# A change to a kernel

A Trainium2 kernel in Tile. Each change is traced through the code before it is run; then its result is given, and at the end why.

## The inputs

From the reference program:

~~~python
D_MODEL = 1024
BATCH = 1
SEQ = 512
DEPTH = 1
N_HEADS = 8
HEAD_DIM = 64
D_ATT = N_HEADS * HEAD_DIM
IDX_HEADS = 8
IDX_DIM = 32
TOPK_MAX = 256
Q_BLOCK = 128
D_RNN = 1024
RNN_BLOCKS = 16
RNN_BW = D_RNN // RNN_BLOCKS
CONV_W = 4
LRU_C = 8.0
D_FF = 2816
EPS = 1e-6
SPLITS = (D_ATT, HEAD_DIM, HEAD_DIM, IDX_HEADS * IDX_DIM, IDX_DIM, IDX_HEADS,
          D_RNN, D_RNN, D_MODEL, D_MODEL)
N_IN = sum(SPLITS)
kernel_name = "hybrid_dsa_rglru_macaron"
_drawn_inputs = setup_inputs
def setup_inputs(seed: int = 0) -> dict:
    key = jax.random.key(seed)
    ks = jax.random.split(key, 24)
    f32 = jnp.float32
    def w(k, shape, fan_in):
        return jax.random.normal(k, shape, f32) * (fan_in ** -0.5)
    def gain(k, shape):
        return 1.0 + 0.01 * jax.random.normal(k, shape, f32)
    u = jax.random.uniform(ks[13], (DEPTH, D_RNN), f32, minval=0.9, maxval=0.999)
    a0 = u ** (1.0 / LRU_C)
    lam = jnp.log(a0) - jnp.log1p(-a0)
    return {
        "x": jax.random.normal(ks[0], (BATCH, SEQ, D_MODEL), f32),
        "ffn1_norm": gain(ks[1], (DEPTH, D_MODEL)),
        "ffn1_wg": w(ks[2], (DEPTH, D_MODEL, D_FF), D_MODEL),
        "ffn1_wu": w(ks[3], (DEPTH, D_MODEL, D_FF), D_MODEL),
        "ffn1_wd": w(ks[4], (DEPTH, D_FF, D_MODEL), D_FF),
        "mix_norm": gain(ks[5], (DEPTH, D_MODEL)),
        "w_in": w(ks[6], (DEPTH, D_MODEL, N_IN), D_MODEL),
        "conv_w": w(ks[7], (DEPTH, CONV_W, D_RNN), CONV_W),
        "conv_b": 0.01 * jax.random.normal(ks[8], (DEPTH, D_RNN), f32),
        "rg_wa": w(ks[9], (DEPTH, RNN_BLOCKS, RNN_BW, RNN_BW), RNN_BW),
        "rg_ba": 0.01 * jax.random.normal(ks[10], (DEPTH, D_RNN), f32),
        "rg_wx": w(ks[11], (DEPTH, RNN_BLOCKS, RNN_BW, RNN_BW), RNN_BW),
        "rg_bx": 0.01 * jax.random.normal(ks[12], (DEPTH, D_RNN), f32),
        "rg_lam": lam,
        "w_att_proj": w(ks[14], (DEPTH, D_ATT, D_MODEL), D_ATT),
        "w_rnn_proj": w(ks[15], (DEPTH, D_RNN, D_MODEL), D_RNN),
        "w_out": w(ks[16], (DEPTH, D_MODEL, D_MODEL), D_MODEL),
        "ffn2_norm": gain(ks[17], (DEPTH, D_MODEL)),
        "ffn2_wg": w(ks[18], (DEPTH, D_MODEL, D_FF), D_MODEL),
        "ffn2_wu": w(ks[19], (DEPTH, D_MODEL, D_FF), D_MODEL),
        "ffn2_wd": w(ks[20], (DEPTH, D_FF, D_MODEL), D_FF),
        "final_norm": gain(ks[21], (D_MODEL,)),
    }
def setup_inputs(seed=0):
    import zlib
    import numpy as np
    out = dict(_drawn_inputs(seed))
    spreads = {}
    factors = {'ffn1_norm': 8.0,
     'mix_norm': 7.183,
     'conv_b': 12.101,
     'rg_ba': 64.0,
     'rg_bx': 64.0,
     'ffn2_norm': 55.463,
     'final_norm': 30.109}
    for name, (base, spread) in spreads.items():
        noise = np.random.default_rng([zlib.crc32(name.encode()), seed]).standard_normal(out[name].shape)
        drawn = base * np.exp(spread * noise) if base else spread * noise
        out[name] = __import__('jax').numpy.asarray(drawn.astype(out[name].dtype))
    for name, factor in factors.items():
        out[name] = (out[name] * factor).astype(out[name].dtype)
    return out
~~~

## The kernel

This version passes the check below. Parts that the changes do not touch are left out, as marked.

~~~python
from contextlib import ExitStack
import numpy as np
import concourse.bass as bass
import concourse.tile as tile
from concourse import mybir
from concourse._compat import with_exitstack
from concourse.masks import make_identity
F32 = mybir.dt.float32
F32R = mybir.dt.float32r
AF = mybir.ActivationFunctionType
ALU = mybir.AluOpType
P = 128
S = 512
D = 1024
KD = D // P
DFF = 2816
KF = DFF // P
NH = 8
HD = 64
TOPK = 128
QB = 128
NQ = S // QB
EPS = 1e-6
NEG = -3.0e38
TAKEN = -3.4e38
SPLIT = -3.2e38
ENGINES = {mybir.EngineType.PE, mybir.EngineType.DVE, mybir.EngineType.Activation, mybir.EngineType.Pool, mybir.EngineType.SP}
CHUNKS = ((0, 7), (7, 14), (14, 22))
EARLY, LATE, SLACK, HEADS = 0.3, 1.0, 0.0, 3
FD, FA = 1.08, 1.0
LEAD = 1
SLACKI = 2.5
GROUP = 4
AS = 3
HI, LO = 0.0, 2.0
SLOTS = 44
QLAG = 10.0
WARM = 8
GATES, SIDE = 1, (1, 2)
V_G1, V_GM, V_G2, V_GF = 0, 8, 16, 24
V_CW, V_CB, V_BA, V_BX, V_LAM = 32, 64, 72, 80, 88
NV = 96
class Plan:
    HOP = 0.15
    def __init__(self):
        self.clear()
    def clear(self):
        self.time = dict.fromkeys(("PE", "DVE", "ACT", "POOL", "SP", "DMA"), 0.0)
        self.ready, self.read, self.table = {}, {}, None
        self.live = {}
    def engine(self, which, engine):
        return Planned(self, which, engine)
    def add(self, which, cost, outs, ins):
        start = self.time[which]
        for i in ins:
            start = max(start, self.ready.get(i.name, -1.0) + self.HOP)
        for o in outs:
            start = max(start, self.ready.get(o.name, -1.0), self.read.get(o.name, -1.0))
        end = self.time[which] = start + cost
        for i in ins:
            self.read[i.name] = max(end, self.read.get(i.name, 0.0))
        for o in outs:
            self.ready[o.name] = end
    def copy(self, out, src):
        size = int(np.prod(out.shape)) * 4
        self.add("SP", 0.65, (), (src,))
        if out.shape[0] == P:
            for n in (self.ready, self.read):
                self.time["SP"] = max(self.time["SP"], n.get(out.name, 0.0))
        self.time["DMA"] = max(self.time["DMA"], self.time["SP"]) + size / 3.4e5
        self.ready[out.name] = self.read[src.name] = self.time["DMA"] + (2.0 if out.shape[0] == P else QLAG)
    def take(self, tag, tile):
        self.live.setdefault(tag, {})[tile.name] = False
        return tile
    def drop(self, *tiles):
        for held in self.live.values():
            for t in tiles:
                if t.name in held:
                    held[t.name] = True
    def free(self, tag, bufs):
        held, now = self.live.setdefault(tag, {}), self.time["PE"]
        for n in [n for n, dropped in held.items() if dropped and self.read.get(n, 0.0) + self.HOP < now]:
            del held[n]
        return bufs - len(held)
class Planned:
    TABLES = {"Exp": "exp", "Tanh": "exp", "Silu": "silu", "Sqrt": "sqrt", "Sigmoid": "sigmoid"}
    def __init__(self, plan, which, engine):
        self.plan, self.which, self.engine = plan, which, engine
# ... lines 89 to 107 left out
    def dma_start(self, out, src):
        self.plan.copy(out, src)
        return self.engine.dma_start(out, src)
    def __getattr__(self, name):
        call = getattr(self.engine, name)
        def emit(*args, **kw):
            given = list(args) + list(kw.values())
            aps = [a for a in given if hasattr(a, "space")]
            outs = aps[:1] + ([kw["accum_out"]] if "accum_out" in kw else [])
            if name == "tensor_tensor_reduce":
                outs.append(args[-1])
            self.plan.add(self.which, self.cost(name, aps, given), outs, aps[1:])
            return call(*args, **kw)
        return emit
@with_exitstack
def hybrid_kernel(ctx, tc, xt, vec, w1u, w1d, wm, wki, wrg, watt, wrnn, wout, w2u, w2d, out):
    nc = tc.nc
    plan = Plan()
    V, A = plan.engine("DVE", nc.vector), plan.engine("ACT", nc.scalar)
    G, T = plan.engine("POOL", nc.gpsimd), plan.engine("PE", nc.tensor)
    Q = plan.engine("SP", nc.sync)
    const = ctx.enter_context(tc.tile_pool(name="const", bufs=1))
    resid = ctx.enter_context(tc.tile_pool(name="resid", bufs=1))
    yp = ctx.enter_context(tc.tile_pool(name="yp", bufs=16))
    big = ctx.enter_context(tc.tile_pool(name="big", bufs=SLOTS))
    ptp = ctx.enter_context(tc.tile_pool(name="ptp", bufs=1))
    raw = ctx.enter_context(tc.tile_pool(name="raw", bufs=3))
    wsp = ctx.enter_context(tc.tile_pool(name="wsp", bufs=3))
    tmp = ctx.enter_context(tc.tile_pool(name="tmp", bufs=4))
    patt = ctx.enter_context(tc.tile_pool(name="patt", bufs=3))
    small = ctx.enter_context(tc.tile_pool(name="small", bufs=4))
    psp = ctx.enter_context(tc.tile_pool(name="psp", bufs=4, space=bass.MemoryType.PSUM))
    f = lambda ap: ap.bitcast(F32)
    cnt = [0]
    def nm(s):
        cnt[0] += 1
        return f"{s}_{cnt[0]}"
    def slot(dt=F32, name="s"):
        return plan.take("slot", big.tile([P, S], dt, tag="slot", name=nm(name)))
    def work(name="t", cols=S):
        return tmp.tile([P, cols], F32, tag="tmp", name=nm(name))
    def awork(name="a"):
        return patt.tile([P, S], F32, tag="att", name=nm(name))
    def psum(tag="mm"):
        return psp.tile([P, S], F32, tag=tag, name=nm(tag))
    def psaux():
        return psum("aux")
    vt = const.tile([P, NV], F32, name="vt")
    x = [resid.tile([P, S], F32, name=f"x{k}") for k in range(KD)]
    ident = const.tile([P, P], F32, name="ident")
    mean = const.tile([P, P], F32, name="mean")
    epst = const.tile([P, 1], F32, name="epst")
    acc = resid.tile([P, S], F32, name="acc")
    rstd = resid.tile([P, S], F32, name="rstd")
    def col(base, k):
        return vt[:, base + k:base + k + 1]
    WMAX = KD * P
    pool_lo = [False]
    def wtiles(cols):
        r = raw.tile([P, WMAX], F32, tag="raw", name=nm("wr"))[:, :cols]
        h = wsp.tile([P, WMAX], F32R, tag="wh", name=nm("wh"))[:, :cols]
        l = wsp.tile([P, WMAX], F32R, tag="wl", name=nm("wl"))[:, :cols]
        return r, h, l
    def wsplit(r, h, l):
        n, t = h.shape[1] / 1e3, plan.time
        if not pool_lo[0] or t["ACT"] + n / 1.2 < t["DVE"] + n / 1.92 + HI:
            A.activation(h, r, AF.Copy)
        else:
            V.tensor_copy(h, r)
        if not pool_lo[0] or t["DVE"] + n / 0.96 + LO < t["POOL"] + n * 2.25:
            V.tensor_sub(l, r, f(h))
        else:
            G.tensor_sub(l, r, f(h))
    def wload(src, cols):
        r, h, l = wtiles(cols)
        Q.dma_start(r, src)
        wsplit(r, h, l)
        return h, l
    def mm3(ps, w, c, y, start, stop):
        h, l = w
        yh, yl = y
        T.matmul(ps, h[:, c], yh, start=start, stop=False)
        T.matmul(ps, h[:, c], yl, start=False, stop=False)
        T.matmul(ps, l[:, c], yh, start=False, stop=stop)
    def gemm(ps, w, ys, ks, first=True, last=True, m=P):
        n = len(ks)
        for i, k in enumerate(ks):
            mm3(ps, w, slice(i * m, (i + 1) * m), ys[k], first and i == 0, last and i == n - 1)
    def split(src, h, l):
        A.activation(h, src, AF.Copy)
        V.tensor_sub(l, src, f(h))
    def square(k, sq, E):
        if E is A:
            A.activation(sq, x[k], AF.Square)
        else:
            E.tensor_mul(sq, x[k], x[k])
    def norm_tile(k, g, E=A):
        if k == 0:
            square(k, acc, E)
        else:
            sq = work("sq")
            square(k, sq, E)
            V.tensor_add(acc, acc, sq)
        yh = yp.tile([P, S], F32R, tag="y", name=nm("yh"))
        yl = yp.tile([P, S], F32R, tag="y", name=nm("yl"))
        A.activation(yh, x[k], AF.Copy, scale=col(g, k))
        V.scalar_tensor_tensor(yl, x[k], col(g, k), f(yh), op0=ALU.mult, op1=ALU.subtract)
        return yh, yl
    def waits(which, *tiles, aux=0, att=0, slots=0, key=None):
        return which, tiles, aux, att, slots, key
    def norm_steps(*sums, blocks=range(NQ)):
        pc, n = psaux(), len(blocks)
        for i, a in enumerate(sums):
            if i:
                yield waits("PE", a)
            for j, b in enumerate(blocks):
                T.matmul(pc[:, j * QB:(j + 1) * QB], a[:, b * QB:(b + 1) * QB], mean, start=i + j == 0,
                         stop=i == len(sums) - 1 and j == n - 1)
        yield waits("ACT", pc)
        sd = small.tile([P, NQ], F32, tag="st", name=nm("sd"))[:, :n]
        A.activation(sd, pc.rearrange("p (b c) -> p b c", c=QB)[:, :n, 0], AF.Sqrt, bias=epst)
        yield waits("DVE", sd)
        rs = small.tile([P, NQ], F32, tag="m8", name=nm("rs"))[:, :n]
        V.reciprocal(rs, sd)
        yield waits("PE", rs)
        pb = psaux()[:, :n * QB]
        for j in range(n):
            T.transpose(pb[:, j * QB:(j + 1) * QB], rs[:, j:j + 1].to_broadcast([P, P]), ident)
        yield waits("ACT", pb)
        A.activation(rstd[:, blocks[0] * QB:(blocks[-1] + 1) * QB], pb, AF.Copy)
    def norm_rest(steps):
        for _ in steps:
            pass
    def ffn_act(pg, pu):
        tg, tu = work("tg"), work("tu")
        V.tensor_mul(tg, pg, rstd)
        A.activation(tg, tg, AF.Silu)
        V.tensor_mul(tu, pu, rstd)
        V.tensor_mul(tu, tu, tg)
        hh, hl = slot(F32R, "hh"), slot(F32R, "hl")
        split(tu, hh, hl)
        return hh, hl
    def ffn_up(y, wu, n0, hs):
        for n in range(n0, KF):
            tag = ("aux", "mm")[n % 2]
            pg, pu = psum(tag), psum(tag)
            gemm(pg, wload(wu[n, 0], KD * P), y, range(KD))
            if n == 0:
                norm = norm_steps(acc)
                for _ in range(3):
                    next(norm)
            gemm(pu, wload(wu[n, 1], KD * P), y, range(KD))
            if n == 0:
                norm_rest(norm)
            hs.append(ffn_act(pg, pu))
    def ffn_down(hs, wd, done, tiles=KD):
        for n in range(tiles):
            po = psum(("mm", "aux")[n % 2])
            for a, b in CHUNKS:
                w = wload(wd[n, :, a * P:b * P], (b - a) * P)
                gemm(po, w, hs, range(a, b), first=a == 0, last=b == KF)
            V.scalar_tensor_tensor(x[n], po, 0.5, x[n], op0=ALU.mult, op1=ALU.add)
            done(n)
# ... lines 271 to 276 left out
    WS = [wtiles(KD * P) for _ in range(3)]
    WP = [psum() for _ in range(3)]
# ... lines 279 to 281 left out
    warm = small.tile([P, 1], F32, tag="st", name="warm")
    A.activation(warm, epst, AF.Silu)
    CH = 2
# ... lines 285 to 300 left out
    norm = norm_steps(acc)
# ... lines 302 to 312 left out
    cc = const.tile([P, 8], F32, name="cc")
    lam = vt[:, V_LAM:V_LAM + 8]
    A.activation(z, lam, AF.Abs)
    A.activation(e, z, AF.Exp, scale=-1.0)
    V.tensor_scalar(z, e, 2.0, None, op0=ALU.add)
# ... lines 318 to 326 left out
    V.scalar_tensor_tensor(cc, cc, 2.0, z, op0=ALU.mult, op1=ALU.add)
    V.tensor_scalar(cc, cc, -8.0, None, op0=ALU.mult)
    hb = vt[:, V_BX:V_BX + 8]
    V.tensor_scalar(hb, hb, 0.5, None, op0=ALU.mult)
    rgw = {}
    def gate_weights(t):
        yield waits("PE", slots=2)
        r, w = slot(F32, "gr")[:, :2 * P], slot(F32R, "gw")
        h, l = w[:, :2 * P], w[:, 2 * P:3 * P]
        Q.dma_start(r, wrg[t])
        yield waits("ACT", r)
        A.activation(h, r, AF.Copy)
        for b in range(2):
            o, c = slice(b * 64, (b + 1) * 64), slice(b * P, (b + 1) * P)
            G.tensor_sub(l[o, :], r[o, c], f(h[o, c]))
        plan.drop(r)
        rgw[t] = h, l
    plan.clear()
    follow = []
    AM, ready = {}, set()
    def aux():
        return plan.take("aux", psaux())
    def att(name):
        return plan.take("att", awork(name))
    def due(item, slack=None):
        if item[0] is None:
            return True
        which, tiles, na, nt, ns, key = item[0]
        now = plan.time["PE"]
        if which == "SP":
            item[0] = None
            return False
        if key and key not in ready:
            return False
        if na > plan.free("aux", 4) or nt > plan.free("att", 3) or ns > plan.free("slot", SLOTS):
            return False
        if slack is not None and which != "PE" and plan.time[which] > now + slack * (1 + (which == "ACT") * AS):
            return False
        margin = EARLY if which != "PE" else -LATE
        return all(plan.ready.get(t.name, 0.0) + plan.HOP <= now + margin for t in tiles)
    def advance(items, item):
        try:
            item[0] = next(item[1])
            return True
        except StopIteration:
            items.remove(item)
            return False
    found = []
    def masks():
        first = slot(F32, "am")
        G.memset(first[:, :QB], 0.0)
        G.affine_select(out=first[:, :QB], in_=first[:, :QB], pattern=[[-1, QB]], base=0,
                        channel_multiplier=1, compare_op=ALU.is_ge, fill=-NEG)
# ... lines 380 to 382 left out
        for n in range(len(steps) + 4):
            if n >= 4:
# ... lines 385 to 397 left out
                if h == 7:
                    G.affine_select(out=am[:, nk - QB:nk], in_=am[:, nk - QB:nk], pattern=[[-1, QB]], base=0,
                                    channel_multiplier=1, compare_op=ALU.is_ge, fill=NEG)
                    AM.setdefault(0, first)
                    found.append((qb, am))
                    if qb == 1:
                        active.append([None, top_keys(), 0, SLACK])
            if 2 <= n < len(steps) + 2:
                qb, h = steps[n - 2]
# ... lines 407 to 421 left out
    def top_keys():
        for _ in range(1, NQ):
            while not found:
                yield waits("SP")
            qb, am = found.pop(0)
            nk = (qb + 1) * QB
            yield waits("DVE", am)
            for r in range(TOPK // 8):
                m8 = small.tile([P, 8], F32, tag="m8", name=nm("m8"))
                V.max(m8, am[:, :nk])
                V.match_replace(am[:, :nk], m8, am[:, :nk], TAKEN)
                yield waits("DVE")
            V.tensor_scalar(am[:, :nk], am[:, :nk], SPLIT, -NEG, op0=ALU.is_gt, op1=ALU.mult)
            AM[qb] = am
            yield waits("DVE")
    def head(qb, half, j, out, before):
        am = AM[qb]
        nk = (qb + 1) * QB
        nw = max(nk, 2 * QB)
        qs = slice(qb * QB, (qb + 1) * QB)
        h = half * 4 + j
        KH, KL = KV
# ... lines 444 to 450 left out
        st = small.tile([P, 4], F32, tag="st", name=nm("st"))
# ... lines 452 to 471 left out
        if not out:
            out["n"] = 0
            for k in ("pth", "ptl"):
                out[k] = ptp.tile([P, NQ * S], F32R, tag=k, name=nm(k)).rearrange("p (b c) -> p b c", c=S)
# ... lines 476 to 506 left out
        for item in list(follow):
# ... lines 508 to 521 left out
    def idle():
        plan.time["PE"] += 3 * S / 2.4e3
        idles.append(1)
        assert len(idles) < 500, [(i[0], i[1]) for i in follow + active]
        tick()
    idles = []
    jobs = []
    def dense(src, n, ys, then, m=P, before=None):
        jobs.append((src, n, ys, then, m) + ((before,) if before else ()))
    def run_jobs():
        raws, ws = [], []
        def fetch():
            if len(raws) < len(jobs):
                src, n, _, _, m = jobs[len(raws)][:5]
                t = wtiles(KD * P)
                Q.dma_start(t[0][:, :n * m], src)
                raws.append(t)
        def prepare():
            if len(ws) < len(jobs):
                n, m = jobs[len(ws)][1], jobs[len(ws)][4]
                r, h, l = raws[len(ws)]
                if m == P:
                    wsplit(r[:, :n * P], h[:, :n * P], l[:, :n * P])
                else:
                    v = lambda t, w: t[:, :n * w].rearrange("p (k c) -> p k c", c=w)
                    rv, hv = v(r, m), v(h, P)
                    A.activation(hv[:, :, 0:m], rv, AF.Copy)
                    A.activation(hv[:, :, m:64], rv[:, :, 0:64 - m], AF.Copy)
                    V.tensor_sub(hv[:, :, 64:64 + m], rv, f(hv[:, :, 0:m]))
                ws.append((h, l))
        for n in range(3):
            fetch()
        for n in range(2):
            prepare()
            fetch()
        for i, (src, n, ys, then, m, *starts) in enumerate(jobs):
            follow.extend([None, start()] for start in starts)
            ps = psum()
            for k in range(n):
                if m == P:
                    mm3(ps, ws[i], slice(k * P, (k + 1) * P), ys[k], k == 0, k == n - 1)
                else:
                    if k:
                        T.matmul(ps[:m, :], ws[i][0][:, k * P:k * P + m], ys[k][1], start=False, stop=False)
                    T.matmul(ps[:64 + m, :], ws[i][0][:, k * P:k * P + 64 + m], ys[k][0], start=k == 0, stop=k == n - 1)
                    if not k:
                        T.matmul(ps[:m, :], ws[i][0][:, k * P:k * P + m], ys[k][1], start=False, stop=False)
                if k == 1:
                    prepare()
                    fetch()
                if k == n - 1:
                    ws[i] = None
                    follow.append([waits("DVE", ps), then(ps)])
                tick()
        while follow:
            idle()
    wi = const.tile([P, NQ * 8], F32, name="wi")
    KI = slot(F32R, "KI")
    QI = []
    for k in ("pth", "ptl"):
        q = ptp.tile([P, NQ * S], F32R, tag=k, name=nm("QI"))
        QI.extend(q[:, j * S:(j + 1) * S] for j in range(4))
    KV, VV, QS = [], [], []
    gates, ATT, rnn, hrec, RN, SGR, SGA, M, MS, y2 = [], [], [], [], [], [], [], [], [], []
    def index_key(ps):
        yield waits("DVE", rstd)
        kw, kl = work("kw"), work("kl")
        V.tensor_mul(kl[:40, :], ps[64:104, :], rstd[64:104, :])
        V.tensor_mul(kw[:40, :], ps[:40, :], rstd[:40, :])
        V.tensor_add(kw[:40, :], kw[:40, :], kl[:40, :])
        yield waits("PE", kw, aux=1)
        pw = aux()
        for b in range(NQ):
            T.transpose(pw[:, b * 8:(b + 1) * 8], kw[32:40, b * QB:(b + 1) * QB], ident[32:40, 32:40])
        for g in range(2):
            A.activation(KI[32 * g:32 * g + 32, :], kw[0:32, :], AF.Copy)
        yield waits("DVE", KI, pw)
        for g in range(2, 4):
            V.tensor_sub(KI[32 * g:32 * g + 32, :], kw[0:32, :], f(KI[0:32, :]))
        V.tensor_scalar(wi, pw[:, :NQ * 8], 8 ** -0.5, 32 ** -0.5, op0=ALU.mult, op1=ALU.mult)
        ready.add("KI")
        plan.drop(pw)
    def index_query(t):
        def then(ps):
            if t == 0:
                yield from norm_steps(acc)
            yield waits("DVE", rstd)
            qf = work("qf")
            V.tensor_mul(qf, ps, rstd)
            yield waits("ACT", qf, slots=2)
            qh, ql = slot(F32R, "qih"), slot(F32R, "qil")
            A.activation(qh, qf, AF.Copy)
            yield waits("DVE", qh)
            V.tensor_sub(ql, qf, f(qh))
            for j in range(4):
                q = QI[4 * t + j]
                for g, src in enumerate((qh, ql, qh, ql)):
                    yield waits("PE", src)
                    Q.dma_start(f(q[32 * g:32 * g + 32, :]), f(src[32 * j:32 * j + 32, :]))
                    yield waits("SP")
                ready.add(4 * t + j + 1)
            plan.drop(qh, ql)
        return then
    def key_value(ps):
        kv = work("kv")
        V.tensor_mul(kv, ps, rstd)
        yield waits("PE", kv, aux=1, slots=3)
        KH, KL = slot(F32R, "KH"), slot(F32R, "KL")
        KV.extend((KH, KL))
        VV.append(slot(F32R, "VV"))
        pv = aux()
        for b in range(NQ):
            T.transpose(pv[:, b * 64:(b + 1) * 64], kv[64:128, b * QB:(b + 1) * QB], ident[64:128, 64:128])
        for o in (slice(0, 64), slice(64, 128)):
            A.activation(KH[o, :], kv[0:64, :], AF.Copy)
        yield waits("ACT", pv)
        vvv = VV[0].rearrange("p (b c) -> p b c", c=P)
        pvv = pv[:, :4 * 64].rearrange("p (b c) -> p b c", c=64)
        A.activation(vvv[:, :, 0:64], pvv, AF.Copy)
        for o in (slice(0, 64), slice(64, 128)):
            V.tensor_sub(KL[o, :], kv[0:64, :], f(KH[0:64, :]))
        yield waits("DVE", VV[0])
        V.tensor_sub(vvv[:, :, 64:128], pvv, f(vvv[:, :, 0:64]))
        plan.drop(pv)
    def query(t):
        def then(ps):
            qf = work("qf")
            V.scalar_tensor_tensor(qf, ps, -1.0, rstd, op0=ALU.mult, op1=ALU.mult)
            yield waits("ACT", qf, slots=2)
            QS.extend(slot(F32R, "QS") for _ in range(2))
            o = (slice(0, 64), slice(64, 128))
            for j in range(2):
                A.activation(QS[2 * t + j][o[j], :], qf[o[j], :], AF.Copy)
            yield waits("DVE", QS[2 * t + 1])
            for j in range(2):
                V.tensor_sub(QS[2 * t + j][o[1 - j], :], qf[o[j], :], f(QS[2 * t + j][o[j], :]))
            if t == 3:
                yield waits("DVE", slots=4)
                for _ in range(4):
                    ATT.append(slot(F32, "ATT"))
                ready.add("QS")
        return then
    def recurrent(t):
        o = slice(0, 64), slice(64, P)
        def then(ps):
            yield waits("DVE", ps, slots=1)
            xp = work("xp")
            V.tensor_mul(xp, ps, rstd)
            xc = slot(F32, "xc")
            V.tensor_scalar(xc, xp, col(V_CW + 24, t), col(V_CB, t), op0=ALU.mult, op1=ALU.add)
            yield waits("DVE", xc)
            for j in range(3):
                V.scalar_tensor_tensor(xc[:, 3 - j:], xp[:, :S - 3 + j], col(V_CW + 8 * j, t), xc[:, 3 - j:],
                                       op0=ALU.mult, op1=ALU.add)
            yield waits("ACT", xc, slots=2)
            xs = [slot(F32R, "xs") for _ in range(2)]
            for b in range(2):
                A.activation(xs[b][o[b], :], xc[o[b], :], AF.Copy)
            yield waits("DVE", xs[1])
            for b in range(2):
                V.tensor_sub(xs[b][o[1 - b], :], xc[o[b], :], f(xs[b][o[b], :]))
            while t not in rgw:
                yield waits("SP")
            yield waits("PE", xs[1], rgw[t][1])
            pgs = []
            h, l = rgw.pop(t)
            for b in range(2):
                pg = psum()
                T.matmul(pg, h[:, b * P:(b + 1) * P], xs[b], start=True, stop=False)
                T.matmul(pg, l[o[b], :], xs[b][o[b], :], start=False, stop=True)
                pgs.append(pg)
            plan.drop(h, *xs)
            yield waits("ACT", *pgs, slots=2)
            r, i = slot(F32, "r"), slot(F32, "i")
            for b in range(2):
                A.activation(i[o[b], :], pgs[b][o[1 - b], :], AF.Tanh, scale=0.5, bias=hb[o[1 - b], t:t + 1])
            fn = AF.Identity if t % GROUP < GROUP - 1 else AF.Sigmoid
            for b in range(2):
                A.activation(r[o[b], :], pgs[b][o[b], :], fn, bias=vt[o[b], V_BA + t:V_BA + t + 1])
            G.tensor_scalar(i, i, 0.5, 0.5, op0=ALU.mult, op1=ALU.add)
            G.tensor_mul(i, i, xc)
            gates.append((t, r, i, xc))
            if t % GROUP < GROUP - 1:
                return
# ... lines 706 to 708 left out
                A.activation(r, r, AF.Sigmoid)
            ths = []
            for t_, r, _, _ in group:
                yield waits("ACT", r, slots=1)
                c = cc[:, t_:t_ + 1]
                th = slot(F32, "th")
                A.activation(th, r, AF.Tanh, scale=c)
                A.activation(r, r, AF.Exp, scale=c)
                a2 = work("a2")
                A.activation(a2, r, AF.Square)
                yield waits("DVE", a2)
                V.scalar_tensor_tensor(th, a2, 1.0, th, op0=ALU.add, op1=ALU.mult)
                ths.append(th)
            yield waits("ACT", th)
            for th in ths:
                A.activation(th, th, AF.Sqrt, scale=-1.0)
            for th, (_, r, i, xc) in zip(ths, group):
                yield waits("DVE", i, th)
                V.tensor_mul(i, i, th)
                V.tensor_tensor_scan(xc, r, i, 0.0, ALU.mult, ALU.add)
                plan.drop(r, i, th)
                hrec.append(xc)
        return then
    GK = (2 / np.pi) ** 0.5
    def gelu_gate(t):
        def then(ps):
            yield waits("DVE", ps, slots=1)
            ge = slot(F32, "ge")
            V.tensor_mul(ge, ps, rstd)
            yield waits("ACT", ge)
            gu = work("gu")
            A.activation(gu, ge, AF.Square)
            yield waits("POOL", gu)
            G.tensor_scalar(gu, gu, 0.044715, 1.0, op0=ALU.mult, op1=ALU.add)
            G.tensor_mul(gu, gu, ge)
            yield waits("ACT", gu)
            A.activation(gu, gu, AF.Tanh, scale=GK)
            yield waits("DVE", gu)
            V.scalar_tensor_tensor(ge, gu, 1.0, ge, op0=ALU.add, op1=ALU.mult)
            while len(hrec) <= t:
                yield waits("SP")
            yield waits("DVE", hrec[t])
            V.scalar_tensor_tensor(ge, ge, 0.5, hrec[t], op0=ALU.mult, op1=ALU.mult)
            plan.drop(hrec[t])
            rnn.append(ge)
            if t < KD - 1:
                return
            for ge in rnn:
                yield waits("ACT", ge, slots=2)
                rh, rl = slot(F32R, "rh"), slot(F32R, "rl")
                A.activation(rh, ge, AF.Copy)
                yield waits("DVE", rh)
                V.tensor_sub(rl, ge, f(rh))
                plan.drop(ge)
                RN.append((rh, rl))
        return then
    def merge_gate(SG):
        def then(ps):
            yield from gate(ps, SG)
        return then
    def gate(ps, SG):
        yield waits("DVE", ps, slots=1)
        sg = slot(F32, "sg")
        SG.append(sg)
        V.tensor_mul(sg, ps, rstd)
        yield waits("ACT", sg)
        A.activation(sg, sg, AF.Tanh, scale=0.5)
    def merge_rnn(ps):
        m = SGR.pop(0)
        yield waits("DVE", m)
        V.scalar_tensor_tensor(m, m, 1.0, ps, op0=ALU.add, op1=ALU.mult)
        M.append(m)
        if len(M) == KD:
            for r in RN:
                plan.drop(*r)
    def merge_att(ps):
        sg = SGA.pop(0)
        yield waits("DVE", sg)
        V.scalar_tensor_tensor(sg, sg, 1.0, ps, op0=ALU.add, op1=ALU.mult)
        m = M.pop(0)
        V.tensor_add(sg, sg, m)
        plan.drop(m)
        yield waits("ACT", sg, slots=2)
        mh, ml = slot(F32R, "mh"), slot(F32R, "ml")
        A.activation(mh, sg, AF.Copy)
# ... lines 794 to 797 left out
    def output(t):
        def then(ps):
            V.scalar_tensor_tensor(x[t], ps, 0.5, x[t], op0=ALU.mult, op1=ALU.add)
            yield waits("ACT", x[t])
            y2.append(norm_tile(t, V_G2))
        return then
    class Late:
        def __init__(self, got):
            self.got = got
        def __getitem__(self, k):
            while len(self.got()) <= k:
                idle()
            return self.got()[k]
    AT = []
    def split_attention():
        while active or todo:
            yield waits("SP")
        for at in ATT:
            yield waits("ACT", at, slots=2)
            h, l = slot(F32R, "ath"), slot(F32R, "atl")
            A.activation(h, at, AF.Copy)
            yield waits("DVE", h)
            V.tensor_sub(l, at, f(h))
            plan.drop(at)
            AT.append((h, l))
    def side():
        for t in range(GATES):
            yield wm[31 + t], KD, y, merge_gate(SGR)
        yield wm[4], KD, y, key_value
        for t in range(4):
            yield wm[t], KD, y, query(t)
        for t in range(GATES, KD):
            yield wm[31 + t], KD, y, merge_gate(SGR)
    pool_lo[0] = True
    rest = side()
    for t in range(2):
        dense(wm[5 + t], KD, y, index_query(t))
    dense(wki, KD, y, index_key, m=40)
    for t in range(KD + LEAD):
        if t < KD:
            jobs[-1] += (lambda t=t: gate_weights(t),)
            dense(wm[7 + t], KD, y, recurrent(t))
        if t >= LEAD:
            dense(wm[15 + t - LEAD], KD, y, gelu_gate(t - LEAD))
        if t % SIDE[1] < SIDE[0]:
            dense(*next(rest))
    for job in rest:
        dense(*job)
    for t in range(KD):
        dense(wrnn[t], KD, Late(lambda: RN), merge_rnn)
    for t in range(KD):
        dense(wm[23 + t], KD, y, merge_gate(SGA), before=split_attention if t == 1 else None)
    for t in range(KD):
        dense(watt[t], 4, Late(lambda: AT), merge_att)
    for t in range(KD):
        dense(wout[t], KD, Late(lambda: MS), output(t))
    with tc.manual_schedule(engines=ENGINES):
        run_jobs()
    pool_lo[0] = False
    hs = []
    ffn_up(y2, w2u, 0, hs)
    def done(n):
        sq = acc if n == 0 else work("sq")
        square(n, sq, A)
        if n:
            V.tensor_add(acc, acc, sq)
        if n % 3 == 2:
            G.tensor_scalar(x[n], x[n], col(V_GF, n), 0.0, op0=ALU.mult, op1=ALU.add)
# ... lines 866 to 871 left out
    V.scalar_tensor_tensor(e, po, 0.5, e, op0=ALU.mult, op1=ALU.add)
# ... lines 873 to 878 left out
        steps.append(norm_steps(acc, last, blocks=(2 * h, 2 * h + 1)))
        next(steps[h])
    pos = [psum()[:, :S // 2] for _ in halves]
    def products(h, i, j):
        for k in range(a + i, min(a + j, b)):
            mm3(pos[h], w, slice((k - a) * P, (k - a + 1) * P), [t[:, halves[h]] for t in hs[k]], k == a, k == b - 1)
    def squares(h):
        c = halves[h]
        V.scalar_tensor_tensor(e[:, c], pos[h], 0.5, e[:, c], op0=ALU.mult, op1=ALU.add)
        V.tensor_mul(last[:, c], e[:, c], e[:, c])
# ... lines 889 to 926 left out
def _tiles(w, kt, m=P):
    k, n = w.shape
    return w.reshape(kt, P, n // m, m).transpose(2, 1, 0, 3).reshape(n // m, P, kt * m)
def _cols(v):
    return v.reshape(-1, KD, P).transpose(2, 0, 1).reshape(P, -1)
# ... lines 932 to 939 left out
    vec = np.concatenate(
        [_cols(i[n]) for n in ("ffn1_norm", "mix_norm", "ffn2_norm", "final_norm")]
        + [_cols(i["conv_w"][0]), _cols(i["conv_b"][0]), _cols(i["rg_ba"][0]), _cols(bx), _cols(i["rg_lam"][0])], axis=1)
# ... lines 943 to 947 left out
        "wm": _tiles(np.concatenate([w[:, :896], w[:, 936:]], axis=1), KD),
        "wki": _tiles(w[:, 896:936], KD, 40)[0],
        "wrg": rg,
        "watt": _tiles(i["w_att_proj"][0], 4),
        "wrnn": _tiles(i["w_rnn_proj"][0], KD),
        "wout": _tiles(i["w_out"][0], KD),
# ... lines 954 to 956 left out
def kernel(**inputs):
    import concourse.bacc as bacc
    from concourse.bass_utils import run_bass_kernel_spmd as run
    arrays = {k: np.ascontiguousarray(v) for k, v in _layout({k: np.asarray(v) for k, v in inputs.items()}).items()}
    nc = bacc.Bacc("TRN2", target_bir_lowering=False, num_devices=1)
    args = [nc.dram_tensor(k, v.shape, mybir.dt.from_np(v.dtype), kind="ExternalInput").ap() for k, v in arrays.items()]
    args.append(nc.dram_tensor("out", (KD, P, S), F32, kind="ExternalOutput").ap())
    with tile.TileContext(nc) as tc:
        hybrid_kernel(tc, *args)
    r = run(nc, [arrays], core_ids=[0])
    return np.ascontiguousarray(r.results[0]["out"].reshape(D, S).T)[None]
~~~

## The check

Each version is built for the chip and then run in the instruction-level simulator with its race detector on. The run must end, and the outputs must be finite and agree with the reference within bounds. A version can fail by a data race, a semaphore race, a deadlock, NaN or inf, wrong values, a read of memory that it has not written, or a refusal by the build. The simulator fills memory that was never written with NaN and refuses most reads of bytes that still belong to an earlier tile. Tile gives a tile its slot at its first write; tiles of one tag take their slots in the order in which the code first writes them, while other ready work may be reordered; a deadlock over slots is found when the kernel is built.

## Change 1, to the kernel above

~~~diff
--- before.py
+++ after.py
@@ -32,8 +32,7 @@
 SLACKI = 2.5
 GROUP = 4
 AS = 3
-HI, LO = 0.0, 2.0
-SLOTS = 44
+SLOTS = 60
 QLAG = 10.0
 WARM = 8
 GATES, SIDE = 1, (1, 2)
@@ -120,7 +119,7 @@
             return call(*args, **kw)
         return emit
 @with_exitstack
-def hybrid_kernel(ctx, tc, xt, vec, w1u, w1d, wm, wki, wrg, watt, wrnn, wout, w2u, w2d, out):
+def hybrid_kernel(ctx, tc, xt, vec, w1u, w1d, wm, wki, wrg, watt, wrnn, wout, w2u, w2d, out, dbg):
     nc = tc.nc
     plan = Plan()
     V, A = plan.engine("DVE", nc.vector), plan.engine("ACT", nc.scalar)
@@ -128,7 +127,6 @@
     Q = plan.engine("SP", nc.sync)
     const = ctx.enter_context(tc.tile_pool(name="const", bufs=1))
     resid = ctx.enter_context(tc.tile_pool(name="resid", bufs=1))
-    yp = ctx.enter_context(tc.tile_pool(name="yp", bufs=16))
     big = ctx.enter_context(tc.tile_pool(name="big", bufs=SLOTS))
     ptp = ctx.enter_context(tc.tile_pool(name="ptp", bufs=1))
     raw = ctx.enter_context(tc.tile_pool(name="raw", bufs=3))
@@ -162,22 +160,14 @@
     def col(base, k):
         return vt[:, base + k:base + k + 1]
     WMAX = KD * P
-    pool_lo = [False]
     def wtiles(cols):
         r = raw.tile([P, WMAX], F32, tag="raw", name=nm("wr"))[:, :cols]
         h = wsp.tile([P, WMAX], F32R, tag="wh", name=nm("wh"))[:, :cols]
         l = wsp.tile([P, WMAX], F32R, tag="wl", name=nm("wl"))[:, :cols]
         return r, h, l
     def wsplit(r, h, l):
-        n, t = h.shape[1] / 1e3, plan.time
-        if not pool_lo[0] or t["ACT"] + n / 1.2 < t["DVE"] + n / 1.92 + HI:
-            A.activation(h, r, AF.Copy)
-        else:
-            V.tensor_copy(h, r)
-        if not pool_lo[0] or t["DVE"] + n / 0.96 + LO < t["POOL"] + n * 2.25:
-            V.tensor_sub(l, r, f(h))
-        else:
-            G.tensor_sub(l, r, f(h))
+        A.activation(h, r, AF.Copy)
+        V.tensor_sub(l, r, f(h))
     def wload(src, cols):
         r, h, l = wtiles(cols)
         Q.dma_start(r, src)
@@ -208,13 +198,12 @@
             sq = work("sq")
             square(k, sq, E)
             V.tensor_add(acc, acc, sq)
-        yh = yp.tile([P, S], F32R, tag="y", name=nm("yh"))
-        yl = yp.tile([P, S], F32R, tag="y", name=nm("yl"))
+        yh, yl = slot(F32R, "yh"), slot(F32R, "yl")
         A.activation(yh, x[k], AF.Copy, scale=col(g, k))
         V.scalar_tensor_tensor(yl, x[k], col(g, k), f(yh), op0=ALU.mult, op1=ALU.subtract)
         return yh, yl
-    def waits(which, *tiles, aux=0, att=0, slots=0, key=None):
-        return which, tiles, aux, att, slots, key
+    def waits(which, *tiles, aux=0, att=0, slots=0, key=None, mm=0):
+        return which, tiles, aux, att, slots, key, mm
     def norm_steps(*sums, blocks=range(NQ)):
         pc, n = psaux(), len(blocks)
         for i, a in enumerate(sums):
@@ -336,29 +325,34 @@
         Q.dma_start(r, wrg[t])
         yield waits("ACT", r)
         A.activation(h, r, AF.Copy)
+        yield waits("DVE", h)
         for b in range(2):
             o, c = slice(b * 64, (b + 1) * 64), slice(b * P, (b + 1) * P)
-            G.tensor_sub(l[o, :], r[o, c], f(h[o, c]))
+            V.tensor_sub(l[o, :], r[o, c], f(h[o, c]))
         plan.drop(r)
         rgw[t] = h, l
     plan.clear()
+    for h, l in y:
+        plan.take("slot", h), plan.take("slot", l)
     follow = []
     AM, ready = {}, set()
     def aux():
         return plan.take("aux", psaux())
+    def main():
+        return plan.take("mm", psum())
     def att(name):
         return plan.take("att", awork(name))
     def due(item, slack=None):
         if item[0] is None:
             return True
-        which, tiles, na, nt, ns, key = item[0]
+        which, tiles, na, nt, ns, key, nm = item[0]
         now = plan.time["PE"]
         if which == "SP":
             item[0] = None
             return False
         if key and key not in ready:
             return False
-        if na > plan.free("aux", 4) or nt > plan.free("att", 3) or ns > plan.free("slot", SLOTS):
+        if nm > plan.free("mm", 4) or na > plan.free("aux", 4) or nt > plan.free("att", 3) or ns > plan.free("slot", SLOTS):
             return False
         if slack is not None and which != "PE" and plan.time[which] > now + slack * (1 + (which == "ACT") * AS):
             return False
@@ -400,6 +394,7 @@
                                     channel_multiplier=1, compare_op=ALU.is_ge, fill=NEG)
                     AM.setdefault(0, first)
                     found.append((qb, am))
+                    Q.dma_start(dbg[qb][:, :nk], am[:, :nk])
                     if qb == 1:
                         active.append([None, top_keys(), 0, SLACK])
             if 2 <= n < len(steps) + 2:
@@ -433,6 +428,7 @@
                 yield waits("DVE")
             V.tensor_scalar(am[:, :nk], am[:, :nk], SPLIT, -NEG, op0=ALU.is_gt, op1=ALU.mult)
             AM[qb] = am
+            Q.dma_start(dbg[4+qb][:, :nk], am[:, :nk])
             yield waits("DVE")
     def head(qb, half, j, out, before):
         am = AM[qb]
@@ -556,7 +552,9 @@
             fetch()
         for i, (src, n, ys, then, m, *starts) in enumerate(jobs):
             follow.extend([None, start()] for start in starts)
-            ps = psum()
+            while plan.free("mm", 4) < 1:
+                idle()
+            ps = main()
             for k in range(n):
                 if m == P:
                     mm3(ps, ws[i], slice(k * P, (k + 1) * P), ys[k], k == 0, k == n - 1)
@@ -583,12 +581,16 @@
         QI.extend(q[:, j * S:(j + 1) * S] for j in range(4))
     KV, VV, QS = [], [], []
     gates, ATT, rnn, hrec, RN, SGR, SGA, M, MS, y2 = [], [], [], [], [], [], [], [], [], []
+    YN = []
     def index_key(ps):
+        for h, l in y:
+            plan.drop(h, l)
         yield waits("DVE", rstd)
         kw, kl = work("kw"), work("kl")
         V.tensor_mul(kl[:40, :], ps[64:104, :], rstd[64:104, :])
         V.tensor_mul(kw[:40, :], ps[:40, :], rstd[:40, :])
         V.tensor_add(kw[:40, :], kw[:40, :], kl[:40, :])
+        plan.drop(ps)
         yield waits("PE", kw, aux=1)
         pw = aux()
         for b in range(NQ):
@@ -600,14 +602,18 @@
             V.tensor_sub(KI[32 * g:32 * g + 32, :], kw[0:32, :], f(KI[0:32, :]))
         V.tensor_scalar(wi, pw[:, :NQ * 8], 8 ** -0.5, 32 ** -0.5, op0=ALU.mult, op1=ALU.mult)
         ready.add("KI")
+        Q.dma_start(dbg[8], f(KI))
+        Q.dma_start(dbg[9][:, :32], wi)
         plan.drop(pw)
     def index_query(t):
         def then(ps):
             if t == 0:
                 yield from norm_steps(acc)
+                follow.append([None, normalize()])
             yield waits("DVE", rstd)
             qf = work("qf")
             V.tensor_mul(qf, ps, rstd)
+            plan.drop(ps)
             yield waits("ACT", qf, slots=2)
             qh, ql = slot(F32R, "qih"), slot(F32R, "qil")
             A.activation(qh, qf, AF.Copy)
@@ -620,11 +626,25 @@
                     Q.dma_start(f(q[32 * g:32 * g + 32, :]), f(src[32 * j:32 * j + 32, :]))
                     yield waits("SP")
                 ready.add(4 * t + j + 1)
+            Q.dma_start(dbg[10+t], qf)
             plan.drop(qh, ql)
         return then
+    def normalize():
+        for k in range(KD):
+            yield waits("DVE", rstd)
+            t = work("yf")
+            V.scalar_tensor_tensor(t, x[k], col(V_GM, k), rstd, op0=ALU.mult, op1=ALU.mult)
+            yield waits("ACT", t, slots=2)
+            h, l = slot(F32R, "yh"), slot(F32R, "yl")
+            A.activation(h, t, AF.Copy)
+            yield waits("DVE", h)
+            V.tensor_sub(l, t, f(h))
+            YN.append((h, l))
     def key_value(ps):
+        yield waits("ACT", ps)
         kv = work("kv")
-        V.tensor_mul(kv, ps, rstd)
+        A.activation(kv, ps, AF.Copy)
+        plan.drop(ps)
         yield waits("PE", kv, aux=1, slots=3)
         KH, KL = slot(F32R, "KH"), slot(F32R, "KL")
         KV.extend((KH, KL))
@@ -645,16 +665,16 @@
         plan.drop(pv)
     def query(t):
         def then(ps):
-            qf = work("qf")
-            V.scalar_tensor_tensor(qf, ps, -1.0, rstd, op0=ALU.mult, op1=ALU.mult)
-            yield waits("ACT", qf, slots=2)
+            yield waits("ACT", ps, slots=2)
             QS.extend(slot(F32R, "QS") for _ in range(2))
             o = (slice(0, 64), slice(64, 128))
             for j in range(2):
-                A.activation(QS[2 * t + j][o[j], :], qf[o[j], :], AF.Copy)
+                A.activation(QS[2 * t + j][o[j], :], ps[o[j], :], AF.Copy, scale=-1.0)
             yield waits("DVE", QS[2 * t + 1])
             for j in range(2):
-                V.tensor_sub(QS[2 * t + j][o[1 - j], :], qf[o[j], :], f(QS[2 * t + j][o[j], :]))
+                V.scalar_tensor_tensor(QS[2 * t + j][o[1 - j], :], ps[o[j], :], -1.0, f(QS[2 * t + j][o[j], :]),
+                                       op0=ALU.mult, op1=ALU.subtract)
+            plan.drop(ps)
             if t == 3:
                 yield waits("DVE", slots=4)
                 for _ in range(4):
@@ -664,15 +684,14 @@
     def recurrent(t):
         o = slice(0, 64), slice(64, P)
         def then(ps):
-            yield waits("DVE", ps, slots=1)
-            xp = work("xp")
-            V.tensor_mul(xp, ps, rstd)
+            yield waits("ACT", ps, slots=1)
             xc = slot(F32, "xc")
-            V.tensor_scalar(xc, xp, col(V_CW + 24, t), col(V_CB, t), op0=ALU.mult, op1=ALU.add)
+            A.activation(xc, ps, AF.Identity, scale=col(V_CW + 24, t), bias=col(V_CB, t))
             yield waits("DVE", xc)
             for j in range(3):
-                V.scalar_tensor_tensor(xc[:, 3 - j:], xp[:, :S - 3 + j], col(V_CW + 8 * j, t), xc[:, 3 - j:],
+                V.scalar_tensor_tensor(xc[:, 3 - j:], ps[:, :S - 3 + j], col(V_CW + 8 * j, t), xc[:, 3 - j:],
                                        op0=ALU.mult, op1=ALU.add)
+            plan.drop(ps)
             yield waits("ACT", xc, slots=2)
             xs = [slot(F32R, "xs") for _ in range(2)]
             for b in range(2):
@@ -682,11 +701,11 @@
                 V.tensor_sub(xs[b][o[1 - b], :], xc[o[b], :], f(xs[b][o[b], :]))
             while t not in rgw:
                 yield waits("SP")
-            yield waits("PE", xs[1], rgw[t][1])
+            yield waits("PE", xs[1], rgw[t][1], mm=2)
             pgs = []
             h, l = rgw.pop(t)
             for b in range(2):
-                pg = psum()
+                pg = main()
                 T.matmul(pg, h[:, b * P:(b + 1) * P], xs[b], start=True, stop=False)
                 T.matmul(pg, l[o[b], :], xs[b][o[b], :], start=False, stop=True)
                 pgs.append(pg)
@@ -698,8 +717,9 @@
             fn = AF.Identity if t % GROUP < GROUP - 1 else AF.Sigmoid
             for b in range(2):
                 A.activation(r[o[b], :], pgs[b][o[b], :], fn, bias=vt[o[b], V_BA + t:V_BA + t + 1])
-            G.tensor_scalar(i, i, 0.5, 0.5, op0=ALU.mult, op1=ALU.add)
-            G.tensor_mul(i, i, xc)
+            plan.drop(*pgs)
+            yield waits("DVE", i)
+            V.scalar_tensor_tensor(i, i, 1.0, xc, op0=ALU.add, op1=ALU.mult)
             gates.append((t, r, i, xc))
             if t % GROUP < GROUP - 1:
                 return
@@ -724,25 +744,23 @@
                 A.activation(th, th, AF.Sqrt, scale=-1.0)
             for th, (_, r, i, xc) in zip(ths, group):
                 yield waits("DVE", i, th)
-                V.tensor_mul(i, i, th)
+                V.scalar_tensor_tensor(i, i, 0.5, th, op0=ALU.mult, op1=ALU.mult)
                 V.tensor_tensor_scan(xc, r, i, 0.0, ALU.mult, ALU.add)
                 plan.drop(r, i, th)
                 hrec.append(xc)
         return then
-    GK = (2 / np.pi) ** 0.5
+    GK, GC = (2 / np.pi) ** 0.5, 0.044715
     def gelu_gate(t):
         def then(ps):
-            yield waits("DVE", ps, slots=1)
-            ge = slot(F32, "ge")
-            V.tensor_mul(ge, ps, rstd)
-            yield waits("ACT", ge)
-            gu = work("gu")
-            A.activation(gu, ge, AF.Square)
-            yield waits("POOL", gu)
-            G.tensor_scalar(gu, gu, 0.044715, 1.0, op0=ALU.mult, op1=ALU.add)
-            G.tensor_mul(gu, gu, ge)
+            yield waits("ACT", ps, slots=1)
+            ge, gu = slot(F32, "ge"), work("gu")
+            A.activation(gu, ps, AF.Square)
+            A.activation(ge, ps, AF.Copy)
+            plan.drop(ps)
+            yield waits("DVE", ge)
+            V.scalar_tensor_tensor(gu, gu, 1 / GC, ge, op0=ALU.add, op1=ALU.mult)
             yield waits("ACT", gu)
-            A.activation(gu, gu, AF.Tanh, scale=GK)
+            A.activation(gu, gu, AF.Tanh, scale=GK * GC)
             yield waits("DVE", gu)
             V.scalar_tensor_tensor(ge, gu, 1.0, ge, op0=ALU.add, op1=ALU.mult)
             while len(hrec) <= t:
@@ -767,16 +785,19 @@
             yield from gate(ps, SG)
         return then
     def gate(ps, SG):
-        yield waits("DVE", ps, slots=1)
+        if SG is SGA and len(SG) == KD - 1:
+            for h, l in YN:
+                plan.drop(h, l)
+        yield waits("ACT", ps, slots=1)
         sg = slot(F32, "sg")
         SG.append(sg)
-        V.tensor_mul(sg, ps, rstd)
-        yield waits("ACT", sg)
-        A.activation(sg, sg, AF.Tanh, scale=0.5)
+        A.activation(sg, ps, AF.Tanh, scale=0.5)
+        plan.drop(ps)
     def merge_rnn(ps):
         m = SGR.pop(0)
         yield waits("DVE", m)
         V.scalar_tensor_tensor(m, m, 1.0, ps, op0=ALU.add, op1=ALU.mult)
+        plan.drop(ps)
         M.append(m)
         if len(M) == KD:
             for r in RN:
@@ -785,6 +806,7 @@
         sg = SGA.pop(0)
         yield waits("DVE", sg)
         V.scalar_tensor_tensor(sg, sg, 1.0, ps, op0=ALU.add, op1=ALU.mult)
+        plan.drop(ps)
         m = M.pop(0)
         V.tensor_add(sg, sg, m)
         plan.drop(m)
@@ -798,7 +820,8 @@
     def output(t):
         def then(ps):
             V.scalar_tensor_tensor(x[t], ps, 0.5, x[t], op0=ALU.mult, op1=ALU.add)
-            yield waits("ACT", x[t])
+            plan.drop(ps)
+            yield waits("ACT", x[t], slots=2)
             y2.append(norm_tile(t, V_G2))
         return then
     class Late:
@@ -820,15 +843,15 @@
             V.tensor_sub(l, at, f(h))
             plan.drop(at)
             AT.append((h, l))
+    yn = Late(lambda: YN)
     def side():
         for t in range(GATES):
-            yield wm[31 + t], KD, y, merge_gate(SGR)
-        yield wm[4], KD, y, key_value
+            yield wm[31 + t], KD, yn, merge_gate(SGR)
+        yield wm[4], KD, yn, key_value
         for t in range(4):
-            yield wm[t], KD, y, query(t)
+            yield wm[t], KD, yn, query(t)
         for t in range(GATES, KD):
-            yield wm[31 + t], KD, y, merge_gate(SGR)
-    pool_lo[0] = True
+            yield wm[31 + t], KD, yn, merge_gate(SGR)
     rest = side()
     for t in range(2):
         dense(wm[5 + t], KD, y, index_query(t))
@@ -836,9 +859,9 @@
     for t in range(KD + LEAD):
         if t < KD:
             jobs[-1] += (lambda t=t: gate_weights(t),)
-            dense(wm[7 + t], KD, y, recurrent(t))
+            dense(wm[7 + t], KD, yn, recurrent(t))
         if t >= LEAD:
-            dense(wm[15 + t - LEAD], KD, y, gelu_gate(t - LEAD))
+            dense(wm[15 + t - LEAD], KD, yn, gelu_gate(t - LEAD))
         if t % SIDE[1] < SIDE[0]:
             dense(*next(rest))
     for job in rest:
@@ -846,14 +869,13 @@
     for t in range(KD):
         dense(wrnn[t], KD, Late(lambda: RN), merge_rnn)
     for t in range(KD):
-        dense(wm[23 + t], KD, y, merge_gate(SGA), before=split_attention if t == 1 else None)
+        dense(wm[23 + t], KD, yn, merge_gate(SGA), before=split_attention if t == 1 else None)
     for t in range(KD):
         dense(watt[t], 4, Late(lambda: AT), merge_att)
     for t in range(KD):
         dense(wout[t], KD, Late(lambda: MS), output(t))
     with tc.manual_schedule(engines=ENGINES):
         run_jobs()
-    pool_lo[0] = False
     hs = []
     ffn_up(y2, w2u, 0, hs)
     def done(n):
@@ -961,6 +983,7 @@
     nc = bacc.Bacc("TRN2", target_bir_lowering=False, num_devices=1)
     args = [nc.dram_tensor(k, v.shape, mybir.dt.from_np(v.dtype), kind="ExternalInput").ap() for k, v in arrays.items()]
     args.append(nc.dram_tensor("out", (KD, P, S), F32, kind="ExternalOutput").ap())
+    args.append(nc.dram_tensor("dbg", (12, P, S), F32, kind="ExternalOutput").ap())
     with tile.TileContext(nc) as tc:
         hybrid_kernel(tc, *args)
     r = run(nc, [arrays], core_ids=[0])
~~~

### Trace

Step 1. The hunks in order.
- `HI, LO` go; `SLOTS` rises from 44 to 60. A `dbg` argument is added; pool `yp` (16 buffers of [P, S]) goes.
- `pool_lo` goes; `wsplit` is ACT copy plus DVE subtract. `norm_tile` takes yh, yl from tag "slot".
- `waits` gains `mm`; `due` unpacks seven fields. `gate_weights` subtracts on DVE. After `plan.clear()`, `y` is retaken in "slot". `main()` accounts tag "mm".
- DMAs to `dbg` read `am` (twice), `KI`, `wi` and the two `qf`.
- `run_jobs` idles until an mm bank is free.
- `index_key` drops `y`; `normalize()` builds `YN` with a `work("yf")`. The remaining projections read `yn` and lose the multiply by `rstd`.
- `key_value`, `query`, `recurrent`, `gelu_gate` and `gate` read PSUM directly; drops of `ps` are added. `output` waits for two slots. The `dbg` tensor is (12, P, S).

Step 2. Space. A slot is 512 * 4 = 2048 bytes. 44 + 16 buffers become 60 + 0, so the SBUF total is unchanged. FFN1 needs 16 (y) + 44 (hs) = 60. In its down phase the new y takes the 16 slots of the old one, whose readers are all earlier in code. FFN2 again needs 60. The count closes.

Step 3. Names. Is `nm` in `due` a clash? It is local to `due`, which makes no tile, so `nm("...")` elsewhere is untouched. `YN`, `GC`, `yn` and `main` are defined before their calls. `normalize()` is called only when the `index_query(0)` generator runs, after its `def`. How `tick` consumes items is left out.

Step 4. `dbg` bounds. Indices are `dbg[qb]` 1..3, `dbg[4+qb]` 5..7, then 8, 9, 10, 11, all below 12. `KI` is written in four 32-row groups, 0..63 by ACT and 64..127 by DVE, before its DMA. `wi` is [128, 32]. Tile orders the later `V.match_replace(am...)` behind the DMA's read. No unwritten bytes are seen.

Step 5. Arithmetic. YN is x * g * rstd split in two, so `ps` is already normalized. GELU: `(x² + 1/GC) * x`, then `Tanh` with `GK * GC`, gives tanh(GK(x + GC x³)). Recurrent gate: `(tanh + 1) * xc`, later `* 0.5 * th`, equals the old `0.5 tanh + 0.5` form. Query: `ps * -1 - f(QS)` is the low part of -ps. Convolution: tap j=0 adds `ps[:, :509]` to `xc[:, 3:]`, j=2 adds `ps[:, :511]` to `xc[:, 1:]`, as before. Values agree.

Step 6. Operand rules. Each new DVE instruction has at most one PSUM tensor: `ps` with SBUF `xc`, or `ps` with `QS`. GpSimd gets no PSUM. PSUM is only read by the new ACT and DVE instructions, and the narrower-write rule is not touched. These are legal.

Step 7. y lifetime. `index_key` drops `y` when its generator starts, after the last k of job 2. The later jobs that read `y` before now use `yn`. YN is dropped in the last `SGA` gate, after the matmuls of the last `yn` job. If an earlier gate has not yet appended, `len(SG) == KD - 1` misses and 16 slots stay counted; FIFO handling makes that unlikely. The mm bank: every `then` drops its `ps`, and `mm=2` is asked only after the recurrent `ps` is dropped. This closes.

Step 8. Tag "tmp" has 4 buffers and the plan does not count it. Inside `manual_schedule` the engines keep emission order, so four held slots make a cycle when each holder's last reader is emitted behind the write that needs a slot on the same engine, or it or something in front of it on its queue waits for that write. Which tmp tiles live across yields now? `qf` used to end at `V.tensor_sub(ql, qf, f(qh))`. Now `Q.dma_start(dbg[10+t], qf)` stands after the 16 small DMAs, each separated by `yield waits("PE", src)` and `yield waits("SP")`. `due` answers an "SP" wait with False once, so 16 DMAs span at least about 16 ticks, two jobs of 8 ticks. Both `qf` tiles are held that long.

Step 9. First trips by tick. Job 0 ends near tick 8. `norm_steps` has four yields, so `qf` of t=0 appears around 17 and its DMAs run from about 21 to 37 or later. Job 1 ends at 16; its `qf` follows rstd and is held until about 37 or later. `normalize` starts near 17. Each of its 8 trips holds one `yf` over `waits("ACT", t, slots=2)` and `waits("DVE", h)`, two of its three phases. Job 2 ends at 24 and `index_key` then writes `kl` and `kw` with no yield between.

Step 10. Count at `V.tensor_mul(kw[:40, :], ...)`: qf0, qf1, yf, kl make 4, and kw is the fifth. `kl` is released by the next DVE instruction, behind kw. `yf` is released by `V.tensor_sub(l, t, f(h))`, also later on DVE. The only exits are the `qf` DMAs on SP.

Step 11. Can SP reach them? Job 3 at k == 1 calls `prepare()`, whose `V.tensor_sub(l, r, f(h))` is behind kw on DVE, then `fetch()`, which writes a raw tile (3 buffers) that this subtract must release. It is emitted near tick 26 once YN[1] exists, ahead of the `qf` DMAs near 37. So kw waits for a qf DMA, that waits behind the fetch on SP, the fetch waits for the DVE subtract, and that is behind kw. The cycle is closed if `yf` is held when `index_key` runs. If `normalize` is between tiles then, the count is four and it passes. `tick` and `cost` are left out, so the exact phase is not settled.

Step 12. Later places. `gu` comes from job 6, after kw and the `qf` tiles are done. `a2` is short, and `kv` is one tile. The assertion on 500 idles depends on hidden costs and is not decided.

Step 13. Weighing. Values, space, bounds and operands hold up. The one fault found is the tmp tag with five live tiles: two long-held `qf`, `yf`, `kl`, `kw` in four buffers. It depends on timing but covers most phases. The forecast is a deadlock found at the build, with a pass as the near alternative.

Verdict before the run: it deadlocks (chance of passing: 42 in 100).

### Result

The version deadlocked.

~~~text
DeadlockException: Deadlock detected!
Tile kw_439_2730 (needed by I-2733, InstTensorTensor from kernel.py::119) is waiting for a slot of tag 'tmp' of pool 'tmp' (bufs=4); all of that tag's slots are held by kl_440_2731, qf_427_2684, qf_437_2712, yf_438_2714.
If the tiles on a line above must be live at the same time, raise bufs= for their tag or give some of them another tag.
  line 987, in kernel: with tile.TileContext(nc) as tc:
~~~

## Trying a fix

Steps 8 to 11 found it: kw_439_2730, written by I-2733, is the fifth tile of 'tmp' (bufs=4) beside kl_440_2731, qf_427_2684, qf_437_2712 and yf_438_2714. The `dbg[10+t]` read must be emitted beside the write of `qf`, not after the 16 copies.

~~~diff
--- before.py
+++ after.py
@@ -614,4 +614,5 @@
             qf = work("qf")
             V.tensor_mul(qf, ps, rstd)
+            Q.dma_start(dbg[10+t], qf)
             plan.drop(ps)
             yield waits("ACT", qf, slots=2)
@@ -627,5 +628,4 @@
                     yield waits("SP")
                 ready.add(4 * t + j + 1)
-            Q.dma_start(dbg[10+t], qf)
             plan.drop(qh, ql)
         return then
~~~

Each `qf` again ends at `V.tensor_sub(ql, qf, f(qh))`, and its debug read precedes that on SP. The first `qf` has likely passed that subtract before `index_key` runs, leaving the second, `yf`, `kl` and `kw`: exactly four. No buffer or byte is added. The margin is zero, so a first `qf` still unsplit would deadlock again, and a later fault may have been hidden. A pass is the likelier end. Chance of passing: 70 in 100.

The patched version gave wrong values.

~~~text
output 0 (1, 512, 1024): relative error 1.539e-01 (under 2e-2 is asked for); farthest at (0, 508, 114): -17.078649520874023 for 16.850391387939453
~~~

### A second try, on top of the first

The first fault is gone; a second, which it hid, now shows as a relative error of 1.539e-01. `plan.clear()` empties `plan.ready`, so `waits("DVE", rstd)` in `index_query(1)` passes before `norm_steps`, run by `index_query(0)`, writes `rstd`. The first message fits: `qf_427` stands alone, while `qf_437` and `yf_438` come together. So `qf_427` is likely `index_query(1)`, scaled by FFN1's `rstd`, which spoils four index heads and the key choice. Likely the removed `pool_lo` split, by loading ACT and DVE more, delayed the norm. The repair needs a flag set after the norm. Since both `qf` can then be live with `yf`, `index_key` must also wait until both are split, or `kw` is a fifth tile again.

~~~diff
--- before.py
+++ after.py
@@ -586,5 +586,6 @@
         for h, l in y:
             plan.drop(h, l)
-        yield waits("DVE", rstd)
+        for t in range(2):
+            yield waits("DVE", rstd, key=f"q{t}")
         kw, kl = work("kw"), work("kl")
         V.tensor_mul(kl[:40, :], ps[64:104, :], rstd[64:104, :])
@@ -611,5 +612,6 @@
                 yield from norm_steps(acc)
                 follow.append([None, normalize()])
-            yield waits("DVE", rstd)
+                ready.add("rstd")
+            yield waits("DVE", rstd, key="rstd")
             qf = work("qf")
             V.tensor_mul(qf, ps, rstd)
@@ -621,4 +623,5 @@
             yield waits("DVE", qh)
             V.tensor_sub(ql, qf, f(qh))
+            ready.add(f"q{t}")
             for j in range(4):
                 q = QI[4 * t + j]
~~~

Both queries now read `rstd` in program order after its write. Tag "tmp" holds at most two `qf` and one `yf`, and later `yf`, `kl` and `kw`: three each time. The wait keeps one more mm bank counted for a while, within four, and `idle` moves the plan on. The risk is that the wrong values come from an order slip in a left-out line instead, since the stale read is inferred from tile numbers. Chance of passing: 72 in 100.

The patched version passed the check.

The pass bears out that the order of `rstd` was the fault behind the wrong values. It does not show that `qf_427` belonged to `index_query(1)`; that, and the extra load as trigger, were guesses resting on the left-out `tick`. The patch cures both faults for the check and was not run on a chip. It gives up an early `index_key`, and its `q0`/`q1` waits were not tested alone. The plan still does not count `tmp`.

## Why change 1 failed

Under `manual_schedule` an engine keeps the order of emission, so a write that finds no free slot needs a release that does not itself wait for that write. A release emitted earlier can serve, and so can one emitted later on another engine, unless it or something in front of it on that engine waits for the write. That all four slots were held comes from the message. The plan never counted `tmp`: before the change, with no `yf` and no late reader, two `qf`, `kl` and `kw` made four.

The second rule concerns values. Tile orders a read behind the writes emitted before it, so a reader emitted before the new write of `rstd` takes the old one. `waits("DVE", rstd)` does not prevent this: after `plan.clear()` the name has no entry, and `plan.ready.get(t.name, 0.0)` counts the tile as ready at time zero. Before the change only timing protected the line, likely because the norm steps ended before job 1 did. The `rstd` flag makes the order certain. The build accepts a stale but written tile, and only the comparison with the reference shows it.

On a chip. The build stops while the instructions are being ordered, so no program exists and nothing reaches a chip.

The trace in hindsight. The forecast of a deadlock was right, and steps 8 to 10 decided it: the five tiles counted are the message's.

Step 10 is false in "The only exits are the `qf` DMAs on SP". One `qf` at most hung on its DMA alone, while qf_437 still lacked its `V.tensor_sub(ql, qf, f(qh))`, behind kw on DVE. The numbers in the message show this: `qih` and `qil` take numbers too, and only yf_438 lies between qf_437 and kw_439. That moving the DMA was enough for the build fits a qf_427 that was already split and hung on its late read alone. Step 11's "kw waits for a qf DMA" can hold only for qf_427.

The fetch link in step 11 remains likely, and its tick numbers, like those of steps 8 and 9, rest on the left-out `tick`. The open phase is settled: yf_438 was held when kw was written.

The trace missed the second fault. Step 9's "its `qf` follows rstd" had no guard behind it, and step 5's "Values agree" and step 13's "The one fault found" compared formulas, not the order of the write and the reads. The patched version passed with that guard. Step 7's "unlikely" about the drop of YN was a guess; the pass gives no sign against it.

To carry over. When a change adds a temporary that lives across yields, or a late debug read of one, to generators interleaved under a manual schedule, count all live tiles of that tag against `bufs`, and check whether the slot planner counts that tag. Check too that a reader in one generator cannot be emitted before the write in another: a tile unknown to the planner may count as ready, so the order needs an explicit flag, or a reader that is started only after the write, as `normalize()` is.
